# A change to a kernel

A Trainium2 kernel in raw Bass. Each change is traced through the code before it is run; then its result is given, and at the end why.

## The inputs

From the reference program:

~~~python
D_MODEL = 1024
BATCH = 1
SEQ = 512
DEPTH = 2
GRID_W = 64
CTX_LEN = 256
N_MIXERS = 2
N_ATTN_LAYERS = (DEPTH + N_MIXERS - 1) // N_MIXERS
N_RET_LAYERS = DEPTH // N_MIXERS
HEAD_DIM = 64
N_HEADS = D_MODEL // HEAD_DIM
N_KV_HEADS = N_HEADS // 4
GQA_GROUP = N_HEADS // N_KV_HEADS
WINDOW = 128
ATTN_BLOCK = 128
ATTN_PROJ = (N_HEADS + 2 * N_KV_HEADS) * HEAD_DIM
RET_HEADS = D_MODEL // 256
RET_QK_DIM = D_MODEL // RET_HEADS
RET_V_DIM = 2 * D_MODEL // RET_HEADS
RET_VWIDTH = 2 * D_MODEL
RET_CHUNK = 128
RET_PROJ = 2 * D_MODEL + 2 * RET_VWIDTH
D_FF = -(-8 * D_MODEL // (3 * 256)) * 256
ROPE_BASE = 10000.0
EPS = 1e-6
NEG_INF = -1e30
N_GROUPS = 4
GROUP_W = D_MODEL // N_GROUPS
HEADS = 4
HEAD_DIM_2 = GROUP_W // HEADS
CHUNK = 128
DIFF_QK = HEAD_DIM_2 // 2
ROT_HALF = DIFF_QK // 2
ROPE_THETA = 10000.0
Q_BLOCK = 128
D_FF_2 = 2816
G_AU, G_AV, G_BX, G_BB, G_BC, G_CF, G_DQ, G_DK, G_DV = range(9)
IN_COLS = 9 * GROUP_W
KV_COL0 = G_DK * GROUP_W
def setup_inputs(seed=0):
    out = dict(first_inputs(seed))
    for name, value in second_inputs(seed + 1).items():
        if name != "x":
            out[name + "_2"] = value
    return out
def setup_inputs(seed=0):
    import zlib
    import numpy as np
    out = dict(_drawn_inputs(seed))
    spreads = {}
    factors = {'norm1_g': 6.986,
     'norm2_g': 5.839,
     'attn_q_norm': 8.0,
     'attn_k_norm': 8.0,
     'attn_sink': 8.0,
     'ret_gn_g': 8.0,
     'norm1_g_2': 5.331,
     'norm2_g_2': 26.606,
     'gmlp_bs_2': 64.0,
     'lambda_q1_2': 41.89,
     'lambda_k1_2': 5.937,
     'lambda_q2_2': 119.643,
     'lambda_k2_2': 8.0,
     'subln_g_2': 200.0,
     'final_g_2': 23.787,
     'gmlp_ws_2': 2.704}
    for name, (base, spread) in spreads.items():
        noise = np.random.default_rng([zlib.crc32(name.encode()), seed]).standard_normal(out[name].shape)
        drawn = base * np.exp(spread * noise) if base else spread * noise
        out[name] = jnp.asarray(drawn.astype(out[name].dtype))
    for name, factor in factors.items():
        out[name] = (out[name] * factor).astype(out[name].dtype)
    return out
~~~

## The kernel

This version passes the check below. Parts that the changes do not touch are left out, as marked.

~~~python
from contextlib import ExitStack
import concourse.bass as bass
from concourse import mybir
import numpy as np
ALU = mybir.AluOpType
ACT = mybir.ActivationFunctionType
F32 = mybir.dt.float32
F32R = mybir.dt.float32r
BF16 = mybir.dt.bfloat16
AX = mybir.AxisListType.X
P = 128
D = 1024
KT = D // P
S = 512
# ... lines 15 to 19 left out
LAST = [len(c) - 1 for c in CHUNKS]
HALVED = (0, 2)
TAIL_AT = 4
WIDE_DOWN = (0, 4, 4, 3)
EARLY = [(3, v) for v in range(16)]
MORE = ((), (2, 5), (2, 5))
H = 512
RING = 6
Q = 384
NV = 6 * D // P
NA = 6 * D // 512
A0 = 4
EPS = 1e-6
UNIT = KT * P
ALL = ((0, S, 0), (S, T, 1))
IMG = ((0, S, 0),)
U0 = -(S + P)
# ... lines 37 to 43 stand in the diff
        self.handles, self.n = {}, {}
    def handle(self, name):
        if name not in self.handles:
            self.handles[name] = self.ctx.enter_context(self.nc.semaphore(name))
            self.n[name] = 0
        return self.handles[name]
    def up(self, name, event, by=1):
        h = self.handle(name)
        self.n[name] += by
        self.values[name, event] = self.n[name]
        return h, by
# ... lines 55 to 60 stand in the diff
    return (3 if ch == 0 else 0) if l in HALVED else CHUNKS[l][ch]
def halves_order(l, ch):
    js = range(plain(l, ch), CHUNKS[l][ch])
    out = []
    for j in js:
        if j == js[0]:
            out += [(j, 1), (j, 2), (j, 6), (j, 7), (j, 5)]
        elif j < js[-1]:
            out += [(j, 1), (j - 1, 3), (j - 1, 4), (j, 6), (j, 7), (j, 2), (j, 5)]
        else:
            out += [(j, 1), (j - 1, 3), (j - 1, 4), (j, 6), (j, 7), (j, 5), (j, 2), (j, 4), (j, 3)]
    return out
def side(l, j, nj):
    return (nj - 1 - j) % 2 if l in HALVED else 0
def plan_units():
    units, first = [], {}
# ... lines 77 to 97 left out
        self.keys, self.place, self.before, self.pairs = [], {}, {}, []
# ... lines 99 to 144 left out
        self.before[key] = max(held)[1] if held else None
# ... lines 146 to 160 left out
class Memory:
    def __init__(self, nc, ctx, W):
# ... lines 163 to 165 left out
        self.X = t("X", [P, KT, T])
# ... lines 167 to 177 left out
        self.CAC = t("CAC", [P, 2, KT, 32])
        self.CIN = t("CIN", [P, 2, KT, 2])
# ... lines 180 to 182 left out
        self.ONE = t("ONE", [P, P])
        self.EPSC = t("EPSC", [P, 1])
        self.LG = t("LG", [P, 8])
        self.CW = t("CW", [P, 2, FT, 3])
        self.FG = t("FG", [P, KT])
        self.PS = [ctx.enter_context(nc.psum_tensor(f"PS{b}", [P, 1024], F32)) for b in range(4)]
        self.LT = [self.MOD[:, 3, 4 * i:4 * i + 4, :].rearrange("p a b -> p (a b)") for i in range(4)]
# ... lines 190 to 200 left out
    def tile(self, name, shape, dt=F32):
        n = 2 if dt == BF16 else 4
        for s in shape[1:]:
            n *= s
        out = self.nc.alloc_sbuf_tensor_at(name, shape, dt, offset=self.top)
# ... lines 206 to 221 left out
    def first_ada(self, stage):
        self.AR0 = []
        for i, at in enumerate(FIRST_ADA):
            self.top = stage + at
            self.AR0.append(self.tile(f"AR0{i}", [P, 4, 512]))
        self.top = stage + FIRST_ADA[1] + 4 * 2048
        self.EV0 = self.tile("EV0", [P, 512])
    def feed_forward(self):
        t, stage = self.tile, self.top
        self.WK = [t(f"WK{i}", [P, T]) for i in range(4)]
# ... lines 232 to 380 left out
def square_place(M, tag, k):
    return M.SQ4[k - 4] if tag == "1b" else M.WK[k % 2]
# ... lines 383 to 393 left out
    return M.NORM[tag in ("1a", "2a", "3a", "final")][:2]
# ... lines 395 to 398 left out
    return M.NORM[tag in ("1a", "2a", "3a", "final")][2][(KT * g + k) % 5][:, 0:b - a]
# ... lines 400 to 457 left out
                at["up", ch, j] = tiles
# ... lines 459 to 468 left out
def tensor_program(PE, M, on, FIRST):
    PS, HH, HL, WH, WL = M.PS, M.HH, M.HL, M.hi, M.lo
    def product(u, dst, src, nk, segs, after=None, ready=None, between=None):
# ... lines 472 to 474 left out
        hi, lo = src
# ... lines 476 to 509 left out
    def product_tail(u, src, nk, tag, after):
        hi, lo = src
# ... lines 512 to 522 left out
    def mean_part(tag, g, i):
        a, b, _ = groups(tag)[g]
        left = KT - alone(tag)
        PE.wait_ge(*(on("squared", (tag, alone(tag) + i - 1, g)) if i else on("square_summed", piece(tag, alone(tag) - 1, g))))
        t = square_place(M, tag, alone(tag) + i - 1)[:, a:b] if i else M.WK[2][:, a:b]
        mm = PE.matmul(mean_place(PS, tag)[:, a:b], M.ONE[:, :], t, start=(i == 0), stop=(i == left))
# ... lines 529 to 563 left out
                    mm.then_inc(*on.up("product", u + v))
    def product_rows(u, nk, k0, width, tiles, dst, first, last, ready=None, paired=False, event=None, between=None, done=True):
        PE.wait_ge(*on("w_lo", u))
        for at in range(nk * len(tiles)):
            if between:
                between(at)
            k, m = (at // len(tiles), tiles[at % len(tiles)]) if ready else (at % nk, tiles[at // nk])
            if ready and m == tiles[0]:
                PE.wait_ge(*on(ready[0], (*ready[1:], k0 + k)))
            for i, (h, w) in enumerate(((HH, WH), (HH, WL), (HL, WH))):
                mm = PE.matmul(dst(m), h[:, k0 + k, m * P:(m + 1) * P], w(u)[:, k * width:(k + 1) * width],
                               start=(first and k == 0 and i == 0 and not (paired and m % 2)),
                               stop=(last and k == nk - 1 and i == 2 and not (paired and m % 2 == 0)))
            if event and k == nk - 1 and event(m):
                mm.then_inc(*on.up(*event(m)))
        if done:
# ... lines 580 to 586 stand in the diff
                mm = PE.matmul(M.acc[32 * q:32 * q + 32, :], M.CAC[:, l // 2, 4 * half + q, :], buf[half][:, q, :],
                               start=(half == 0), stop=(half == 1))
            mm.then_inc(*on.up("ada_sum", (l, nb, half)))
    def ada_turn(l, nb, ev):
        PE.wait_ge(*on("ada_copied", (l, nb)))
        for s in range(4):
            c = FIRST_PARTS[nb] * 8 + 2 * s
            mm = PE.matmul(M.tr[:, c:c + 2], ev[:, s * P:(s + 1) * P], M.SEL[:, :],
                           start=True, stop=True)
        mm.then_inc(*on.up("ada_turned", (l, nb)))
    def before_part(l, nb):
        return (l, nb - 1) if nb else (l - 1, NA - 1) if l else None
    def first_mean_square():
# ... lines 600 to 609 stand in the diff
        if k == 2:
            ada_turn(0, 2, M.EV0)
            first_part(3)
        if k == 3:
            ada_turn(0, 3, M.EV0)
    def project(l, segs, between=None):
        u = FIRST["out", l]
        if l == 0:
            PE.wait_ge(*on("o_lo", (5, 1)))
        if l:
            product_pair(u, PS, segs, ("mix_lo", l), between)
        for n in range(2 * (l > 0), KT - 2):
            product(u + n, PS[n % 2], (HH, HL), KT, segs, ("x_out", (l, n - 2)) if n > 1 else None)
        product_tail(u + KT - 2, (HH, HL), KT, f"{l}b", [("x_out", (l, n)) for n in (KT - 4, KT - 3)])
    def halves(l, ch):
        up, nj, c0 = FIRST["up", l, ch], CHUNKS[l][ch], start(l, ch)
# ... lines 626 to 714 left out
    def context_mean(k):
        if k == 5:
            PE.wait_ge(*on("context_squared", 0))
            PE.matmul(mean_place(PS, "2a")[:, S:T], M.ONE[:, :], M.WK[2][:, S:T], start=True, stop=True).then_inc(
                *on.up("mean_square", ("2a", 0)))
    def attention():
        u = FIRST["qkv"]
        buf = (flat(M.aV, 0, 8).rearrange("p (a n) -> p a n", a=4), M.aAR)
# ... lines 723 to 728 left out
        def beside(p, at, squares_at, turn_at):
            if at == squares_at and p != 1:
                square_sum(p)
            if at == turn_at and p > 1:
                ada_turn(0, A0 + QK[p], M.aKF)
        product_pair(u, PS, ALL, ("h_lo", "0a", 0), beside_first)
        for p in range(2, 10):
# ... lines 736 to 740 left out
            ada_sum(0, A0 + QK[p], buf, (0, A0 + QK[p] - 1))
        for half in range(2):
# ... lines 743 to 746 left out
        for step in range(HEADS + LAG + 2):
# ... lines 748 to 871 left out
    def mixers(l):
# ... lines 873 to 946 left out
        for step in range(len(heads) + 3):
# ... lines 948 to 975 left out
            else:
                fourier(step - 6 * pace)
            j = step - 2
            if 0 <= j < len(heads):
                PE.wait_ge(*on("d_prob", (l, j)))
                PE.wait_ge(*(on("d_turned", (l, j - 1)) if j else on("dv_copied", (l, 1))))
                if j > 3 and j % 4 == 0:
                    PE.wait_ge(*on("d_out", (l, heads[j - 4][0])))
                for m in range(heads[j][2]):
                    mm = PE.transpose(PS[2][:, m * P:(m + 1) * P], M.dP[0][j % 3][:, m * P:(m + 1) * P], M.dID[:, :])
                mm.then_inc(*on.up("d_transposed", (l, j)))
        def square_sums(k):
            for t in range(2 if k == 2 else 0):
                PE.wait_ge(*on("o_squared", (l, t)))
                PE.wait_ge(*(on("mix_lo", (l, 5)) if t else on("d_out", (l, heads[-1][0]))))
                for a, b, _ in segs:
# ... lines 992 to 999 stand in the diff
    attention()
    project(0, ALL)
    feed_forward(0)
    retention()
    feed_forward(1)
    for l in (2, 3):
        project(l, segments(l), mixers(l))
        feed_forward(l)
    for i in range(2):
        mean_part("final", 1, i)
def scalar_program(AC, M, on, FIRST, W):
    PS, X, HH, MOD = M.PS, M.X, M.HH, M.MOD
    COPY, SQUARE, IDENT, EXP = ACT.Copy, ACT.Square, ACT.Identity, ACT.Exp
    def refill(place):
        for u in W.batch.get(place, ()):
            refill_one(u)
# ... lines 1016 to 1026 left out
    def ada_copy(l, nb, ev):
        AC.wait_ge(*on("ada_sum", (l, nb, 1)))
        if nb:
            AC.wait_ge(*on("ada_turned", (l, nb - 1)))
        AC.activation(ev, M.acc, COPY).then_inc(*on.up("ada_copied", (l, nb)))
    def rsqrt(tag, dst, var, tmp, ready):
        AC.wait_ge(*on(*ready))
        AC.activation(dst, var, ACT.Abs_reciprocal_sqrt, bias=M.EPSC[:, 0:1]).then_inc(*on.up("rsqrt", tag))
        AC.wait_ge(*on("rsqrt", tag))
        AC.activation(tmp, dst, SQUARE, scale=0.5 ** 0.5).then_inc(*on.up("rsqrt_half", tag))
    def square(tag, k, n):
        AC.activation(M.WK[k % 2][:, 0:n], X[:, k, 0:n], SQUARE).then_inc(*on.up("squared", (tag, k)))
# ... lines 1039 to 1043 left out
    def first_norm():
        for k in range(KT):
# ... lines 1046 to 1052 left out
            for a, b, j in ALL:
                i = AC.activation(t[:, a:b], t[:, a:b], IDENT, bias=MOD[:, 0, k, j:j + 1], scale=M.SCL[:, 0, 0, k, j:j + 1])
# ... lines 1055 to 1057 left out
    def tail_square(tag, k, g):
# ... lines 1059 to 1061 left out
        AC.activation(square_place(M, tag, k)[:, a:b], X[:, k, a:b], SQUARE).then_inc(*on.up("squared", (tag, k, g)))
# ... lines 1063 to 1140 left out
    def turned_high(l, n):
        AC.wait_ge(*on("t_raw", (l, n)))
        if n == 3:
            AC.wait_ge(*on("product", FIRST["up", l, 0] + 2 * plain(l, 0) - 1))
            dst, src = HH[:, 0:4, Q:T], M.TF[:, 4:8, 0:Q]
        else:
            dst, src = M.XH[:, n], M.X2[:, :, :] if n == 1 else M.XF[:, n]
        AC.activation(dst, src, COPY).then_inc(*on.up("t_hi", (l, n)))
    def halves(l, ch, ada):
        up, nj, c0 = FIRST["up", l, ch], CHUNKS[l][ch], start(l, ch)
# ... lines 1151 to 1154 left out
        def place(j):
            s = side(l, j, nj)
            return M.WK[2 * s], M.WK[2 * s + 1], half_banks(PS, s)
# ... lines 1158 to 1164 left out
        def silu(j, h):
            SG = place(j)[0][:, h * Q:h * Q + Q]
            AC.wait_ge(*on("joined", (l, c0 + j, 7 if h else 4)))
            AC.activation(SG, SG, ACT.Silu).then_inc(*on.up("gate_half", (l, c0 + j, h)))
# ... lines 1169 to 1172 left out
        def middle(j):
            AC.wait_ge(*on("joined", (l, c0 + j, 4)))
            AC.activation(PS[3][:, 0:T], place(j)[0][:, :], COPY, scale=M.CW[:, l - 2, c0 + j, 1:2]).then_inc(
                *on.up("conv_mid", (l, c0 + j)))
        def conv_silu(j):
            AC.wait_ge(*on("gate_taken_conv", (l, c0 + j)))
            AC.activation(place(j)[0][:, :], PS[3][:, 0:T], ACT.Silu).then_inc(*on.up("gate_silu", (l, c0 + j)))
# ... lines 1180 to 1182 left out
        for q, (_, _) in enumerate(order):
# ... lines 1184 to 1196 left out
            if ch == 0 and i == 1 and j == js[1]:
                AC.wait_ge(*on("cb_load", ada))
                AC.activation(M.CB[:, :, :], M.CB[:, :, :], ACT.Silu).then_inc(*on.up("cb", ada))
# ... lines 1200 to 1221 left out
    def feed_forward(l, ada, tag):
# ... lines 1223 to 1225 left out
        for ch, nj in enumerate(CHUNKS[l]):
            up, down, c0 = FIRST["up", l, ch], FIRST["down", l, ch], start(l, ch)
            for j in range(plain(l, ch)):
                jj, u, s = c0 + j, up + 2 * j, side(l, j, nj)
                SG, HF = M.WK[2 * s], M.WK[2 * s + 1]
# ... lines 1231 to 1237 left out
                if l < 2:
                    AC.activation(SG[:, 0:n], gate[:, 0:n], ACT.Silu).then_inc(*on.up("gate_taken", (l, jj)))
                else:
                    AC.activation(SG[:, 0:n], gate[:, 0:n], COPY, scale=M.CW[:, l - 2, jj, 1:2]).then_inc(*on.up("conv_mid", (l, jj)))
# ... lines 1242 to 1244 left out
                    AC.activation(SG[:, 0:n], SG[:, 0:n], ACT.Silu).then_inc(*on.up("gate_silu", (l, jj)))
                if jj == 0 and ada is not None and l not in HALVED:
                    AC.wait_ge(*on("cb_load", ada))
                    AC.activation(M.CB[:, :, :], M.CB[:, :, :], ACT.Silu).then_inc(*on.up("cb", ada))
# ... lines 1249 to 1257 left out
            if l in HALVED:
                halves(l, ch, ada)
# ... lines 1260 to 1270 left out
    def attention():
        u = FIRST["qkv"]
        def key_high(half):
            src = M.aQ[:, 6 + half, :]
            AC.wait_ge(*on("rope", 8 + half))
            AC.wait_ge(*on("rope_ctx", 8 + half))
            for g in range(2):
                own, other = slice(64 * g, 64 * g + 64), slice(64 - 64 * g, 128 - 64 * g)
                kg = M.aK[:, 2 * half + g, :, :]
                for i, (a, b) in enumerate(((0, L), (L, T))):
                    AC.activation(kg[own, 0, a:b], src[own, a:b], COPY).then_inc(*on.up("k_hi", (half, g, i)))
                    AC.activation(kg[other, 1, a:b], src[own, a:b], COPY).then_inc(*on.up("k_hi2", (half, g, i)))
        for p, n in enumerate(QK):
# ... lines 1284 to 1290 left out
            AC.activation(M.aSQ[:, :], PS[p % 2][:, 0:T], SQUARE).then_inc(*on.up("q_squared", n))
            refill(u + p + 2)
            if n < 8:
                ada_copy(0, A0 + n, M.aKF[:, 0:512])
# ... lines 1295 to 1298 left out
                AC.wait_ge(*on("k_hi2", (n - 6, 1, 1)))
            dst = M.aQ[:, n, S:T] if n < 8 else M.aQ[:, n - 2, 0:L]
            AC.activation(dst, raw[:, S:T], COPY).then_inc(*on.up("rope_ctx", n))
            if p in (3, 4):
                key_high(p - 3)
        def stack(b, g):
            own = slice(64 * g, 64 * g + 64)
            dst = M.aQS[b % 2][:].rearrange("p (t g) n -> p g t n", g=2)
            if b > 1:
                AC.wait_ge(*on("a_scores", 16 * b - 17))
            AC.activation(dst[own, g], M.aQ[own, :, b * P:(b + 1) * P], COPY).then_inc(*on.up("q_hi", (b, g)))
        AC.wait_ge(*on("rope", QK[-1]))
        for g in range(2):
            stack(0, g)
        for v in range(2):
            refill(u + 12 + v)
        for i in range(3):
# ... lines 1316 to 1321 stand in the diff
                w = len(keys(i // 16)) * P
                AC.wait_ge(*on("a_transposed", i))
                if i > 3:
                    AC.wait_ge(*on("a_values", (i - 4) // 2))
                AC.activation(M.aPT[i % 4][:, 0:w], PS[2][:, 0:w], COPY).then_inc(*on.up("a_turned", i))
            i = step
            if i < HEADS:
                b, n = i // 16, i % 16
                w = len(keys(b)) * P
                AC.wait_ge(*on("a_max", i))
                AC.wait_ge(*on("a_sink", i))
                AC.activation(M.aP[i % 4][:, 0:w + 1], M.aP[i % 4][:, 0:w + 1], EXP, bias=M.aNM[:, n:n + 1], scale=-1.0,
                              accum_out=M.aRSM[:, n:n + 1]).then_inc(*on.up("a_exp", i))
                if n in (4, 9) and b < 5:
                    stack(b + 1, n // 9)
            i = step - LAG - 3
# ... lines 1338 to 1343 left out
    def retention():
# ... lines 1345 to 1352 left out
        for h in range(4):
# ... lines 1354 to 1362 left out
            for e in range(2):
                refill(u + 6 + e)
                AC.wait_ge(*on("product", u + 4 + e))
                AC.activation(M.rG[:, e, :], bank(PS, 1 + 2 * e), ACT.Silu).then_inc(*on.up("r_gate", (h, e)))
            refill(u + 8)
            lf, lb = M.LG[:, h:h + 1], M.LG[:, h + 4:h + 5]
            AC.wait_ge(*on("r_dist", (h, 1)))
            AC.activation(M.rDC[:, :], M.rDC[:, :], EXP, scale=lf).then_inc(*on.up("r_decay_exp", (h, 0)))
            AC.activation(M.rTMP, M.rTMP, EXP, scale=lb).then_inc(*on.up("r_decay_exp", (h, 1)))
# ... lines 1372 to 1387 left out
            def gate(e):
                AC.wait_ge(*on("product", u + 8 + e))
                AC.activation(M.rG[:, e, :], bank(PS, 2 * e - 4), ACT.Silu).then_inc(*on.up("r_gate", (h, e)))
# ... lines 1391 to 1396 left out
            for e in range(4):
                AC.wait_ge(*on("r_values", (h, e)))
                AC.activation(M.rSQ[:, e, :], bank(PS, RS_BANKS[e]), SQUARE).then_inc(*on.up("r_squared", (h, e)))
# ... lines 1400 to 1426 left out
    def mixers(l):
# ... lines 1428 to 1438 left out
        for q, t in enumerate((T1, T2)):
            mm = nt // 2
            AC.activation(t[:, 0:mm * L], flat(M.AV, q * mm, (q + 1) * mm), SQUARE).then_inc(*on.up("av_squared", (l, q)))
# ... lines 1442 to 1447 left out
        for p in range(ROWS_AT):
# ... lines 1449 to 1451 left out
            if p == 5:
                AC.wait_ge(*on("lambda_dots", l))
                AC.activation(M.LAM[:, 0:2], M.LAM[:, 0:2], EXP).then_inc(*on.up("lambda_exp", l))
# ... lines 1455 to 1459 left out
        def middle(v):
            AC.wait_ge(*on("conv_product", (l, v)))
            AC.activation(T2[:, 0:n], T1[:, 0:n], COPY, scale=M.SW[:, v, 1:2]).then_inc(*on.up("sconv_mid", (l, v)))
# ... lines 1463 to 1491 left out
        for step in range(len(heads) + 3):
# ... lines 1493 to 1507 left out
            if j < len(heads):
                w = heads[j][2] * P
                for mp in range(2):
                    p = M.dP[mp][j % (3 - mp)][:, 0:w]
                    AC.wait_ge(*on("d_max", (l, j, mp)))
                    AC.activation(p, p, EXP, bias=M.dNM[:, j % 4, mp:mp + 1], scale=-1.0,
                                  accum_out=M.dRL[:, j % 4, mp:mp + 1]).then_inc(*on.up("d_exp", (l, j, mp)))
            if step < 6 * pace and step % pace == pace - 1:
                z_copy(ROWS_AT + step // pace)
            if step in (2 * pace + 1, 5 * pace + 1):
                middle(step // (3 * pace))
            if step >= 6 * pace:
                fourier(step - 6 * pace)
        N = [*M.dP[0], M.dP[1][0]]
        AC.wait_ge(*on("d_out", (l, heads[-1][0])))
        for t in range(2):
            AC.activation(N[t][:, 0:n], M.OD[:, t, 0:n], SQUARE).then_inc(*on.up("o_squared", (l, t)))
        for t in range(2):
            rsqrt(("o", l, t), N[2 + t][:, 0:n], PS[2 + t][:, 0:n], N[t][:, 0:n], ("o_square_sum", (l, t)))
# ... lines 1527 to 1543 stand in the diff
    refill(1)
    ada_copy(0, 1, M.EV0[:, :])
    first_norm()
    attention()
    project(0, "0b", T)
    norm("0b", 0, 1, lambda v, g: ("x_out", (0, KT - 2 + v, g)), FIRST["up", 0, 0])
    feed_forward(0, 1, "1a")
    norm("1a", 1, 0, lambda v, g: ("x_down", (0, LAST[0], KT - 2 + v, g)), FIRST["ret"])
    retention()
    norm("1b", 1, 1, lambda v, g: ("r_out", (3, 2 + v, g)), FIRST["up", 1, 0])
    feed_forward(1, 2, "2a")
    norm_image(FIRST["zin", 2])
    for l in (2, 3):
        n = segments(l)[-1][1]
        mixers(l)
        AC.wait_ge(*on("mix_lo", (l, 7)))
        project(l, f"{l}b", n)
# ... lines 1561 to 1565 left out
def vector_program(VE, M, on, FIRST, W):
    PS, X, HH, HL, MOD, SCL = M.PS, M.X, M.HH, M.HL, M.MOD, M.SCL
# ... lines 1568 to 1573 left out
    def step(ins, event):
        ins.then_inc(*on.up("step", event))
        VE.wait_ge(*on("step", event))
# ... lines 1577 to 1602 left out
    def ada_bias(l):
        VE.wait_ge(*on("ada_taken", ada_order(l - 1)[-1]))
        for j in range(2):
            n = NV if j in ada_columns(l, NV - 1) else 2 * KT
            i = VE.tensor_tensor(MOD[:, l, 0:n, j], MOD[:, l, 0:n, j], M.ADB[:, l, 0:n], ALU.add)
        step(i, ("mod", l, 0))
        scales(l, 0, 0, NV)
    def newton(tag, dst, var, tmp):
        VE.wait_ge(*on("rsqrt_half", tag))
        step(VE.scalar_tensor_tensor(tmp, var, EPS, tmp, ALU.add, ALU.mult), ("newton", tag))
        VE.scalar_tensor_tensor(dst, tmp, 1.5, dst, ALU.subtract, ALU.mult, reverse0=True).then_inc(*on.up("rms", tag))
        VE.wait_ge(*on("rms", tag))
    def first_norm():
        newton("0a", M.RI[:, 0:T], PS[2][:, 0:T], M.RS[:, 0:T])
        def scaled(k):
            if k > 4:
# ... lines 1619 to 1624 stand in the diff
                for j in range(2):
                    i = VE.tensor_tensor(MOD[:, 0, v:v + 4, j], tr[:, v:v + 4, j], M.ADB[:, 0, v:v + 4], ALU.add)
            step(i, ("mod", 0, ("first", k0)))
            for j in range(2):
                i = VE.scalar_tensor_tensor(SCL[:, 0, 0, k0:k0 + 4, j], MOD[:, 0, KT + k0:KT + k0 + 4, j], 1.0,
                                            M.GN[:, 0, 0, k0:k0 + 4], ALU.add, ALU.mult)
            step(i, ("scl", 0, ("first", k0)))
        def low(k):
            VE.wait_ge(*on("h_hi", ("0a", 0, k)))
            VE.tensor_tensor(HL[:, k, :], M.TT[k % 5][:, :], HH[:, k, :].bitcast(F32),
                             ALU.subtract).then_inc(*on.up("h_lo", ("0a", 0, k)))
        scaled(0)
        scaled(1)
        refill(0)
        refill(1)
        finish(0)
# ... lines 1641 to 1653 left out
    def scaled(tag, l, which, g, k):
# ... lines 1655 to 1659 left out
        VE.scalar_tensor_tensor(scaled_tile(M, tag, g, k), X[:, k, a:b], SCL[:, l, which, k, j:j + 1], RI[:, a:b],
# ... lines 1661 to 1729 left out
    def last_norm():
        def scale(g, tiles):
            a, b, _ = groups("final")[g]
            for k in tiles:
                VE.scalar_tensor_tensor(X[:, k, a:b], X[:, k, a:b], M.FG[:, k:k + 1], norm_tiles(M, "final")[0][:, a:b], ALU.mult,
                                        ALU.mult).then_inc(*on.up("final", (k, g)))
        update = down_tail(3, "final")
# ... lines 1737 to 1739 left out
        scale(0, range(4))
        update(0, 1)
        scale(0, range(4, KT))
        update(1, 1)
        root("final", 1)
        scale(1, range(KT))
    def down(l, ch, m, segs, src):
        VE.wait_ge(*on("product", FIRST["down", l, ch] + m))
        for a, b, j in segs:
            i = VE.scalar_tensor_tensor(X[:, m, a:b], src[:, a:b], MOD[:, l, 40 + m, j:j + 1], X[:, m, a:b], ALU.mult, ALU.add)
        i.then_inc(*on.up("x_down", (l, ch, m)))
    def down_tail(l, tag):
        def update(v, g):
# ... lines 1753 to 1755 left out
            VE.scalar_tensor_tensor(X[:, m, a:b], tail_place(PS, tag, v, g), MOD[:, l, 40 + m, j:j + 1], X[:, m, a:b],
                                    ALU.mult, ALU.add).then_inc(*on.up("x_down", (l, LAST[l], m, g)))
        return update
    def out_tail(l):
        def update(v, g):
# ... lines 1761 to 1763 left out
            VE.scalar_tensor_tensor(X[:, n, a:b], tail_place(PS, f"{l}b", v, g), MOD[:, l, 16 + n, j:j + 1], X[:, n, a:b],
                                    ALU.mult, ALU.add).then_inc(*on.up("x_out", (l, n, g)))
        return update
    def retention_tail(v, g):
        a, b, _ = groups("1b")[g]
        VE.wait_ge(*(on("product", FIRST["ret"] + 62 + v) if g else on("tail", ("1b", v))))
        for e in range(2):
            f = 4 + 2 * v + e
            i = VE.scalar_tensor_tensor(X[:, f, a:b], PS[v][:, 512 * g + L * e:512 * g + L * e + L], MOD[:, 1, 16 + f, 0:1],
                                        X[:, f, a:b], ALU.mult, ALU.add)
        i.then_inc(*on.up("r_out", (3, 2 + v, g)))
    def project(l, segs):
        u = FIRST["out", l]
        for n in range(KT - 2):
            VE.wait_ge(*on("product", u + n))
            for a, b, j in segs:
                i = VE.scalar_tensor_tensor(X[:, n, a:b], PS[n % 2][:, a:b], MOD[:, l, 16 + n, j:j + 1], X[:, n, a:b],
# ... lines 1781 to 1786 stand in the diff
        dst, a, b = ((M.XF[:, 0], M.TF[:, 0:4, Q:T], M.TF[:, 0:4, 0:Q]), (M.X2[:, :, :], M.TF[:, 4:8, Q:T], M.XF[:, 0]),
                     (M.XF[:, 2], M.TF[:, 4:8, Q:T], M.TF[:, 0:4, Q:T]),
                     (M.TF[:, 4:8, 0:Q], M.TF[:, 4:8, 0:Q], M.X2[:, :, :]))[n]
        if n in (1, 3):
            VE.wait_ge(*on("t_raw", (l, n // 2)))
        VE.tensor_tensor(dst, a, b, ALU.subtract).then_inc(*on.up("t_raw", (l, n)))
    def turned_low(l, n):
        VE.wait_ge(*on("t_hi", (l, n)))
        if n == 3:
            dst, src, hi = HL[:, 0:4, Q:T], M.TF[:, 4:8, 0:Q], HH[:, 0:4, Q:T]
        else:
            dst, src, hi = M.XL[:, n], M.X2[:, :, :] if n == 1 else M.XF[:, n], M.XH[:, n]
        VE.tensor_tensor(dst, src, hi.bitcast(F32), ALU.subtract).then_inc(*on.up("t_lo", (l, n)))
    def weight_sum(u, i):
        up, gate, SF, before = M.WR[u % 3], M.WR[(u + 1) % 3], M.SF, W.pair_before[u]
        if before is not None and i != 7:
# ... lines 1803 to 1814 left out
    def halves(l, ch, ada):
        up, nj, c0 = FIRST["up", l, ch], CHUNKS[l][ch], start(l, ch)
# ... lines 1817 to 1821 left out
        def place(j):
            s = side(l, j, nj)
            return M.WK[2 * s], M.WK[2 * s + 1], half_banks(PS, s)
# ... lines 1825 to 1865 left out
        for q in range(len(order)):
# ... lines 1867 to 1906 left out
            if i == 1 and ("up", ch, j) in slots:
                if ch == 0:
                    VE.wait_ge(*on("cb", ada))
                ada_tiles(l, slots["up", ch, j])
# ... lines 1911 to 1922 left out
    def feed_forward(l, ada):
        segs = segments(l)
        n = segs[-1][1]
        slots = ada_slots(l) if ada is not None else {}
        for ch, nj in enumerate(CHUNKS[l]):
            up, first, c0 = FIRST["up", l, ch], FIRST["down", l, ch], start(l, ch)
            for j in range(plain(l, ch)):
                jj, u, s = c0 + j, up + 2 * j, side(l, j, nj)
                SG, HF = M.WK[2 * s], M.WK[2 * s + 1]
# ... lines 1932 to 1946 left out
                if ada is not None and l not in HALVED:
                    if jj == 0:
                        VE.wait_ge(*on("cb", ada))
                    ada_tiles(l, slots["up", ch, j][:1])
# ... lines 1951 to 1972 left out
                if ada is not None and l not in HALVED:
                    ada_tiles(l, slots["up", ch, j][1:])
            if l in HALVED:
                halves(l, ch, ada)
            for m in range(KT if ch < LAST[l] else KT - 1 if l == 1 else KT - 2):
# ... lines 1978 to 1991 left out
                if ada is not None:
                    ada_tiles(l, slots.get(("down", ch, m), ()))
                if ada is not None and ch == LAST[l] and m == 0:
                    ada_bias(ada)
    def attention():
        u = FIRST["qkv"]
        VE.wait_ge(*on("table", "attention"))
        def key_low(half):
            src = M.aQ[:, 6 + half, :]
            for g in range(2):
                own, other = slice(64 * g, 64 * g + 64), slice(64 - 64 * g, 128 - 64 * g)
                kg = M.aK[:, 2 * half + g, :, :]
                for i, (a, b) in enumerate(((0, L), (L, T))):
                    hi = kg[own, 0, a:b].bitcast(F32)
                    VE.wait_ge(*on("k_hi", (half, g, i)))
                    VE.tensor_tensor(kg[own, 1, a:b], src[own, a:b], hi, ALU.subtract)
                    VE.tensor_tensor(kg[other, 0, a:b], src[own, a:b], hi, ALU.subtract).then_inc(*on.up("k_lo", (half, g, i)))
# ... lines 2009 to 2020 left out
            if n in (6, 7):
                VE.wait_ge(*on("k_hi2", (n - 6, 1, 1)))
                VE.wait_ge(*on("k_lo", (n - 6, 1, 1)))
            dst = M.aQ[:, n, 0:S] if n < 8 else M.aQ[:, n - 2, L:T]
            VE.tensor_tensor(dst, raw[:, 0:S], M.aT2[:, :], ALU.add).then_inc(*on.up("rope", n))
            if p in (3, 4):
                key_low(p - 3)
        def stack(b, g):
            own, other = slice(64 * g, 64 * g + 64), slice(64 - 64 * g, 128 - 64 * g)
            dst = M.aQS[b % 2][:].rearrange("p (t g) n -> p g t n", g=2)
            VE.wait_ge(*on("q_hi", (b, g)))
            VE.tensor_tensor(dst[other, g], M.aQ[own, :, b * P:(b + 1) * P], dst[own, g].bitcast(F32),
                             ALU.subtract).then_inc(*on.up("q_stacked", (b, g)))
        VE.wait_ge(*on("rope", QK[-1]))
        for g in range(2):
            stack(0, g)
        ada_finish(0, 2, 4 * A0, NV)
# ... lines 2038 to 2043 stand in the diff
        VE.wait_ge(*on("aSK", 0))
        for at in range(HEADS + LAG + 5):
            i = at
            if i < HEADS:
                b, n = i // 16, i % 16
                w = len(keys(b)) * P
                VE.wait_ge(*on("a_scores", i))
                m0 = P if b == 0 or b > 3 else 0
                if i > 3:
                    VE.wait_ge(*on("a_transposed", i - 4))
                VE.tensor_tensor_reduce(M.aP[i % 4][:, 0:w], PS[n % 2][:, 0:w], M.aMK[:, m0:m0 + w], -0.125,
                                        M.aSK[:, n:n + 1], ALU.add, ALU.min, M.aNM[:, n:n + 1]).then_inc(*on.up("a_max", i))
            i = at - 1
            if 0 <= i < HEADS:
                b, n = i // 16, i % 16
                w = len(keys(b)) * P
                VE.wait_ge(*on("a_exp", i))
# ... lines 2061 to 2073 left out
    def retention():
# ... lines 2075 to 2096 left out
        for h in range(4):
# ... lines 2098 to 2189 left out
            for n in range(4 if h < 3 else 2):
                half = n % 2
                VE.wait_ge(*on("product", o + n))
                for v in range(2):
                    f = 2 * n + v
                    i = VE.scalar_tensor_tensor(X[:, f, 0:S], PS[half][:, 512 * v:512 * v + 512], MOD[:, 1, 16 + f, 0:1],
                                                X[:, f, 0:S], ALU.mult, ALU.add)
                i.then_inc(*on.up("r_out", (h, n)))
                refill(o + 2 + n)
    def mixers(l):
# ... lines 2200 to 2225 left out
            VE.tensor_scalar(LAM[:, 2:3], LAM[:, 2:3], lam0, -1.0, ALU.add, ALU.mult).then_inc(*on.up("step", ("lambda", l, 2)))
            VE.tensor_scalar(M.SLG[:, :], M.SLG[:, :], 1.0 - lam0, None, ALU.mult).then_inc(*on.up("step", ("subln", l)))
# ... lines 2228 to 2281 left out
        def low(k, a, b, src, event):
            VE.wait_ge(*on("mix_hi", event))
            VE.tensor_tensor(HL[:, k, a:b], src, HH[:, k, a:b].bitcast(F32), ALU.subtract).then_inc(*on.up("mix_lo", event))
# ... lines 2285 to 2315 left out
                step(VE.reciprocal(sums, sums), ("d_sum", l, j))
                VE.tensor_tensor(sums[:, 1:2], sums[:, 1:2], LAM[:, 2:3], ALU.mult)
                step(VE.tensor_scalar(p0[:, 0:w], p0[:, 0:w], sums[:, 0:1], None, ALU.mult), ("d_first", l, j))
                VE.scalar_tensor_tensor(p0[:, 0:w], p1[:, 0:w], sums[:, 1:2], p0[:, 0:w], ALU.mult,
                                        ALU.add).then_inc(*on.up("d_prob", (l, j)))
            if 0 < at <= 6 * pace and at % pace == 0:
                refill(u + mix_place(ROWS_AT + at // pace - 1) + 2)
            for v in range(2):
                if at in (pace * (3 * v + 2), pace * (3 * v + 2) + 2):
                    conv(v, (at - pace * (3 * v + 2)) // 2)
                if at == pace * (3 * v + 3):
                    conv(v, 2)
            fourier(at - 6 * pace)
        N = [*M.dP[0], M.dP[1][0]]
        for t in range(2):
            newton(("o", l, t), N[2 + t][:, 0:n], PS[2 + t][:, 0:n], N[t][:, 0:n])
            VE.scalar_tensor_tensor(M.OD[:, t, 0:n], M.OD[:, t, 0:n], M.SLG[:, 0:1], N[2 + t][:, 0:n],
# ... lines 2333 to 2343 stand in the diff
        step(VE.tensor_tensor(s1, s1, z, ALU.mult), "log2")
        step(VE.tensor_tensor(s2, s1, s1, ALU.mult), "log3")
        step(VE.tensor_scalar(series, s2, 1.0 / 17, 1.0 / 15, ALU.mult, ALU.add), "log4")
        for n in (13, 11, 9, 7, 5, 3, 1):
            step(VE.tensor_tensor(series, series, s2, ALU.mult), ("log5", n))
            step(VE.tensor_scalar(series, series, 1.0 / n, None, ALU.add), ("log6", n))
        step(VE.tensor_tensor(series, series, s1, ALU.mult), "log7")
        step(VE.tensor_scalar(LG, LG, 0.0, None, ALU.min), "log8")
        step(VE.scalar_tensor_tensor(LG, series, -2.0, LG, ALU.mult, ALU.add), "log9")
# ... lines 2353 to 2360 stand in the diff
    norm("0b", 0, 1, out_tail(0), FIRST["up", 0, 0])
    feed_forward(0, 1)
    norm("1a", 1, 0, down_tail(0, "1a"), FIRST["ret"])
    retention()
    norm("1b", 1, 1, retention_tail, FIRST["up", 1, 0])
    feed_forward(1, 2)
    norm_image(FIRST["zin", 2])
    for l in (2, 3):
        mixers(l)
        project(l, segments(l))
        norm(f"{l}b", l, 1, out_tail(l), FIRST["up", l, 0])
        feed_forward(l, 3 if l == 2 else None)
        if l == 2:
            norm("3a", 3, 0, down_tail(2, "3a"), FIRST["zin", 3])
    last_norm()
def pool_program(PO, M, on, dram):
    X, WK = M.X, M.WK
    def squares(tag, n):
        PO.memset(WK[2][:, 0:n], 0.0).then_inc(*on.up("square_summed", (tag, -1)))
# ... lines 2380 to 2383 left out
        for event, a, b, k in pieces:
            PO.wait_ge(*on("squared", event))
            PO.wait_ge(*on("square_summed", done))
            PO.tensor_tensor(WK[2][:, a:b], WK[2][:, a:b], WK[k % 2][:, a:b], ALU.add).then_inc(*on.up("square_summed", event))
            done = event
    def modulation(f, n):
        order = ada_order(f)
        if n == 0:
            PO.dma_start(flat(M.CB, 0, 2), dram["cb"][min((f + 1) // 2, 1)]).then_inc(*on.up("cb_load", f + 1, 16))
        if n > 1:
            PO.wait_ge(*on("ada_taken", order[n - 2]))
        l, v = order[n]
        PO.dma_start(M.AT[n % 2][:, :], dram["adat"][l - 1, v]).then_inc(*on.up(f"mod_load{n % 2}", (l, v), 16))
    def feed_forward(l):
        PO.wait_ge(*(on("t_lo", (l, 3)) if l in HALVED else on("h_lo", (f"{l}b", 1, KT - 1))))
        for n in range(len(ada_order(l))):
            modulation(l, n)
    def context_square(k):
        SUM = WK[2][:, S:T]
        if k == 0:
            PO.wait_ge(*on("x_load", 1))
            PO.tensor_tensor(SUM, X[:, 0, S:T], X[:, 0, S:T], ALU.mult).then_inc(*on.up("context_step", 0))
            return
        t = WK[k % 2][:, S:T]
        if k > 2:
            PO.wait_ge(*on("context_step", (k - 2, 1)))
        PO.tensor_tensor(t, X[:, k, S:T], X[:, k, S:T], ALU.mult).then_inc(*on.up("context_step", (k, 0)))
        PO.wait_ge(*on("context_step", (k, 0)))
        i = PO.tensor_tensor(SUM, SUM, t, ALU.add)
        i.then_inc(*(on.up("context_step", (k, 1)) if k < KT - 1 else on.up("context_squared", 0)))
    def attention():
        PO.wait_ge(*on("aSK", 0))
        for i in range(HEADS):
            w, n = len(keys(i // 16)) * P, i % 16
            if i > 3:
                PO.wait_ge(*on("a_transposed", i - 4))
            PO.tensor_copy(M.aP[i % 4][:, w:w + 1], M.aSK[:, n:n + 1]).then_inc(*on.up("a_sink", i))
    for t, name in ((M.CIN, "cin"), (M.SEL, "sel"), (M.LG, "decay"), (M.ADB, "adb"), (M.GN, "gn"), (M.FG, "finalg"), (M.CW, "ffnconv")):
# ... lines 2422 to 2428 stand in the diff
    feed_forward(0)
    PO.wait_ge(*on("d_lo", (0, LAST[0], CHUNKS[0][-1] - 1)))
    squares("1a", T)
    PO.wait_ge(*on("y_lo", (3, 3)))
    squares("1b", S)
    for n in range(len(ada_order(1))):
        modulation(1, n)
        if 8 <= n < 16:
            context_square(n - 8)
    PO.wait_ge(*on("d_lo", (1, LAST[1], CHUNKS[1][-1] - 1)))
    squares("2a", S)
    for l in (2, 3):
        segs = segments(l)
        PO.wait_ge(*on("mix_lo", (l, 7)))
        squares(f"{l}b", segs[-1][1])
        if l == 2:
            feed_forward(2)
        PO.wait_ge(*on("d_lo", (l, LAST[l], CHUNKS[l][-1] - 1)))
        squares("3a" if l == 2 else "final", segs[-1][1])
def sync_program(SP, M, on, FIRST, W, dram, out):
    def load(u):
        if u >= len(W.units):
            return
        tensor, i, n = W.units[u]
        if u > 2:
            for use in W.last_uses(u - 3):
                SP.wait_ge(*on(*use))
        SP.dma_start(M.WR[u % 3][:, 0:n], dram[tensor][i]).then_inc(*on.up(f"load{u % 3}", u, 16))
    def ada(l, nb, half, buf, after=None):
# ... lines 2458 to 2464 stand in the diff
    def feed_forward(l):
        for ch in range(len(CHUNKS[l])):
            for u in range(FIRST["up", l, ch], FIRST["down", l, ch] + KT):
                load(u + 3)
    xt = dram["xt"].rearrange("p (k t) -> p k t", k=KT)
    for q in range(4):
        SP.dma_start(M.X[:, 2 * q:2 * q + 2, :], xt[:, 2 * q:2 * q + 2, :]).then_inc(*on.up(f"x_load{q}", 0, 16))
# ... lines 2472 to 2479 stand in the diff
                        (M.aQG[:, :], dram["qkgain"])))
    u = FIRST["qkv"]
    buf = (M.aV[:, :, :].rearrange("p (a b) n -> p a (b n)", b=2), M.aAR[:, :, :])
    for n in range(12):
        part = {0: 0}.get(n, n - 2 if 2 < n < 10 else None)
        if part is not None:
            for half in range(2):
                ada(0, A0 + part, half, buf, (0, A0 + part - 1))
        if n == 0:
            load(2)
        load(u + n + 3)
    SP.wait_ge(*on("rope", QK[-1]))
    SP.wait_ge(*on("rope_ctx", QK[-1]))
    SP.wait_ge(*on("ada_sum", (0, NA - 1, 1)))
    for t, src in ((M.aSK[:, :], dram["sink"]), (M.aMK[:, 0:P], dram["mask"][:, 3 * P:4 * P]),
                   (M.aMK[:, 4 * P:5 * P], dram["mask"][:, 5 * P:6 * P])):
        SP.dma_start(t, src).then_inc(*on.up("mask", 0, 16))
# ... lines 2497 to 2503 left out
    for h in range(4):
        for n in range(16):
            if n == 2:
# ... lines 2507 to 2512 left out
                if h == 1:
                    SP.wait_ge(*on("h_lo", ("1a", 1, KT - 1)))
                    SP.dma_start(M.X[:, :, S:T], dram["xc2"].rearrange("p (k t) -> p k t", k=KT)).then_inc(*on.up("x_load", 1, 16))
# ... lines 2516 to 2545 left out
    for g, (a, b, _) in enumerate(groups("final")):
        for k in range(KT):
            SP.wait_ge(*on("final", (k, g)))
            SP.dma_start(out[k][:, a:b], M.X[:, k, a:b]).then_inc(*on.up("stored", 0, 16))
# ... lines 2550 to 2552 left out
    half = dim // 4
# ... lines 2554 to 2559 left out
def layout(x):
    f = np.float32
    a = {k: np.asarray(v) for k, v in x.items()}
    def cols(v):
        v = v.reshape(*v.shape[:-1], -1, P)
# ... lines 2565 to 2568 left out
    cin = np.stack([np.stack([a["c"][0], a["c_ctx"]], 0), np.stack([a["c_2"][0], a["c_ctx_2"]], 0)], 0)
    d["cin"] = cin.reshape(2, 2, KT, P).transpose(3, 0, 2, 1).reshape(P, -1)
# ... lines 2571 to 2574 left out
    sel = np.zeros((P, 2), f)
    for q in range(4):
        for j in range(2):
            sel[32 * q + j, j] = 1
    d["sel"] = sel
    w = np.concatenate([a["ada_w"], a["w_ada_2"]], 0)
    d["ada"] = w[0].reshape(2, 4, P, 12, 512).transpose(3, 0, 2, 1, 4)[FIRST_PARTS].reshape(24, P, 4, 512)
# ... lines 2582 to 2584 left out
    def units(w, kt):
        n = w.shape[1] // P
# ... lines 2587 to 2677 left out
def kernel(**inputs):
# ... lines 2679 to 2681 left out
    nc = program({k: v.shape for k, v in arrays.items()},
# ... lines 2683 to 2686 left out
~~~

## The check

Each version is built for the chip and then run in the instruction-level simulator with its race detector on. The run must end, and the outputs must be finite and agree with the reference within bounds. A version can fail by a data race, a semaphore race, a deadlock, NaN or inf, wrong values, a read of memory that it has not written, or a refusal by the build. The simulator fills memory that was never written with NaN and refuses most reads of bytes that still belong to an earlier tile.

## Change 1, to the kernel above

~~~diff
--- before.py
+++ after.py
@@ -37,7 +37,7 @@
 NU = L + S - U0
 NB = 5 * P + 1
 FIRST_PARTS = [0, 2, 1, *range(3, NA)]
-FIRST_ADA = (30720, 38912, 63488, 87584)
+FIRST_ADA = (30720, 38912, 49152, 57344, 65536, 73728, 87584, 95776)
 class Signals:
     def __init__(self, nc, ctx, values, final):
         self.nc, self.ctx, self.values, self.final = nc, ctx, values, final
@@ -55,6 +55,8 @@
     def __call__(self, name, event):
         v = self.values[name, event] if self.final else self.values.get((name, event), 1)
         return self.handle(name), v
+def ada_slot(nb, half):
+    return 2 * (nb if nb < A0 else nb % 2) + half
 def start(l, ch):
     return sum(CHUNKS[l][:ch])
 def plain(l, ch):
@@ -580,7 +582,7 @@
             mm.then_inc(*on.up("product", u))
     def ada_sum(l, nb, buf, before):
         for half in range(2):
-            PE.wait_ge(*on(f"ada_load{2 * (nb % 2) + half}", (l, nb)))
+            PE.wait_ge(*on(f"ada_load{ada_slot(nb, half)}", (l, nb)))
             if half == 0 and before is not None:
                 PE.wait_ge(*on("ada_copied", before))
             for q in range(4):
@@ -600,10 +602,10 @@
         for k in range(KT):
             PE.wait_ge(*on("squared", ("0a", k)))
             for a, b, _ in ALL:
-                mm = PE.matmul(PS[2][:, a:b], M.ONE[:, :], M.WK[k % 3][:, a:b], start=(k == 0), stop=(k == KT - 1))
+                mm = PE.matmul(PS[2][:, a:b], M.ONE[:, :], M.WK[k % 4][:, a:b], start=(k == 0), stop=(k == KT - 1))
             mm.then_inc(*on.up("x_square_sum", k))
     def first_part(nb):
-        ada_sum(0, nb, M.AR0[2 * (nb % 2):2 * (nb % 2) + 2], before_part(0, nb))
+        ada_sum(0, nb, M.AR0[2 * nb:2 * nb + 2], before_part(0, nb))
     def beside_first(k):
         if k == 1:
             first_part(2)
@@ -992,8 +994,9 @@
                     mm = PE.matmul(PS[2 + t][:, a:b], M.dBD[:, :], (M.dP[0][0], M.dP[0][1])[t][:, a:b], start=True, stop=True)
                 mm.then_inc(*on.up("o_square_sum", (l, t)))
         return square_sums
+    PE.wait_ge(*on("c_zero", 0))
+    first_mean_square()
     PE.wait_ge(*on("c_ready", 0))
-    first_mean_square()
     for nb in range(2):
         first_part(nb)
         ada_turn(0, nb, M.EV0)
@@ -1316,6 +1319,8 @@
             AC.wait_ge(*(on("v_rows", i) if i < 2 else on("product", u + 11)))
             a = (2, 4, 0)[i]
             AC.activation(flat(M.aV, a, a + 2), bank(PS, V_PLACES[i]), COPY).then_inc(*on.up("aV", i))
+        AC.wait_ge(*on("step", "abs"))
+        AC.activation(M.LT[0], M.LT[1], EXP, scale=-1.0).then_inc(*on.up("decay_exp", 0))
         for step in range(HEADS + LAG + 4):
             i = step - LAG
             if 0 <= i < HEADS:
@@ -1527,17 +1532,15 @@
         for t in range(2):
             AC.wait_ge(*on("o_scaled", (l, t)))
             AC.activation(HH[:, 6 + t, 0:n], M.OD[:, t, 0:n], COPY).then_inc(*on.up("mix_hi", (l, 6 + t)))
-    AC.wait_ge(*on("c_zero", 0))
-    AC.wait_ge(*on("small", 0))
-    AC.activation(M.CAC[:, :, :, 0:2], M.CIN[:, :, :, :], ACT.Silu).then_inc(*on.up("c_ready", 0))
-    AC.wait_ge(*on("step", "abs"))
-    AC.activation(M.LT[0], M.LT[1], EXP, scale=-1.0).then_inc(*on.up("decay_exp", 0))
     for k in range(KT):
         if k % 2 == 0:
             AC.wait_ge(*on(f"x_load{k // 2}", 0))
-        if k > 2:
-            AC.wait_ge(*on("x_square_sum", k - 3))
-        AC.activation(M.WK[k % 3][:, :], X[:, k, :], SQUARE).then_inc(*on.up("squared", ("0a", k)))
+        if k > 3:
+            AC.wait_ge(*on("x_square_sum", k - 4))
+        AC.activation(M.WK[k % 4][:, :], X[:, k, :], SQUARE).then_inc(*on.up("squared", ("0a", k)))
+    AC.wait_ge(*on("c_zero", 0))
+    AC.wait_ge(*on("c_load", 0))
+    AC.activation(M.CAC[:, :, :, 0:2], M.CIN[:, :, :, :], ACT.Silu).then_inc(*on.up("c_ready", 0))
     rsqrt("0a", M.RI[:, 0:T], PS[2][:, 0:T], M.RS[:, 0:T], ("x_square_sum", KT - 1))
     ada_copy(0, 0, M.EV0[:, :])
     refill(0)
@@ -1619,6 +1622,7 @@
                 VE.wait_ge(*on("h_lo", ("0a", 0, k - 5)))
             VE.tensor_tensor(M.TT[k % 5][:, :], X[:, k, :], M.RI[:, :], ALU.mult).then_inc(*on.up("h_scaled", ("0a", 0, k)))
         def finish(k0):
+            VE.wait_ge(*on("small", 0))
             VE.wait_ge(*on("ada_turned", (0, 1 + k0 // 2)))
             tr = M.tr.rearrange("p (v j) -> p v j", j=2)
             for v in (k0, KT + k0):
@@ -1781,6 +1785,8 @@
                                             ALU.mult, ALU.add)
             i.then_inc(*on.up("x_out", (l, n)))
             refill(u + n + 2)
+            if l == 0 and n == 1:
+                log_sigmoid()
     def turned(l, n):
         tag = f"{l}b"
         VE.wait_ge(*on("h_whole", (tag, 1, 3 if n == 0 else KT - 1)))
@@ -2038,6 +2044,7 @@
         for v in range(2):
             refill(u + 12 + v)
         VE.wait_ge(*on("rope_ctx", QK[-1]))
+        log_sigmoid_abs()
         VE.memset(M.aMK[:, P:4 * P], 0.0)
         VE.wait_ge(*on("mask", 0))
         VE.tensor_scalar(M.aSK[:, :], M.aSK[:, :], -1.0, None, ALU.mult).then_inc(*on.up("aSK", 0))
@@ -2333,11 +2340,13 @@
                                     ALU.mult, ALU.mult).then_inc(*on.up("o_scaled", (l, t)))
         for t in range(2):
             low(6 + t, 0, n, M.OD[:, t, 0:n], (l, 6 + t))
+    def log_sigmoid_abs():
+        s1, LG = M.LT[1], M.LG[:, :]
+        step(VE.tensor_scalar(s1, LG, -1.0, None, ALU.mult), "neg")
+        step(VE.tensor_tensor(s1, s1, LG, ALU.max), "abs")
     def log_sigmoid():
         z, s1, s2, series = M.LT
         LG = M.LG[:, :]
-        step(VE.tensor_scalar(s1, LG, -1.0, None, ALU.mult), "neg")
-        step(VE.tensor_tensor(s1, s1, LG, ALU.max), "abs")
         VE.wait_ge(*on("decay_exp", 0))
         step(VE.tensor_scalar(s1, z, 2.0, None, ALU.add), "log0")
         step(VE.reciprocal(s1, s1), "log1")
@@ -2353,8 +2362,6 @@
     VE.memset(M.ONE[:, :], 1.0 / D)
     VE.memset(M.EPSC[:, :], EPS)
     VE.memset(M.CAC[:, :, :, :], 0.0).then_inc(*on.up("c_zero", 0))
-    VE.wait_ge(*on("small", 0))
-    log_sigmoid()
     first_norm()
     attention()
     project(0, ALL)
@@ -2422,7 +2429,8 @@
         ap = t[:, :] if len(t.shape) == 2 else t[:].rearrange(
             {3: "p a b -> p (a b)", 4: "p a b c -> p (a b c)"}[len(t.shape)])
         src = dram[name]
-        PO.dma_start(ap, src if len(src.shape) == 2 else src.rearrange("p a b c -> p (a b c)")).then_inc(*on.up("small", 0, 16))
+        PO.dma_start(ap, src if len(src.shape) == 2 else src.rearrange("p a b c -> p (a b c)")).then_inc(
+            *on.up("c_load" if name in ("cin", "sel") else "small", 0, 16))
     attention()
     PO.wait_ge(*on("o_lo", (5, 1)))
     squares("0b", T)
@@ -2458,7 +2466,7 @@
         if after is not None:
             SP.wait_ge(*on("ada_sum", (*after, half)))
         SP.dma_start(buf[half], dram["ada"][(nb + l * NA) * 2 + half]).then_inc(
-            *on.up(f"ada_load{2 * (nb % 2) + half}", (l, nb), 16))
+            *on.up(f"ada_load{ada_slot(nb, half)}", (l, nb), 16))
     def table(name, loads):
         for t, src in loads:
             SP.dma_start(t, src).then_inc(*on.up("table", name, 16))
@@ -2472,8 +2480,8 @@
     buf = [t[:, :, :] for t in M.AR0]
     for nb in range(A0):
         for half in range(2):
-            ada(0, nb, half, buf[2 * (nb % 2):2 * (nb % 2) + 2], (0, nb - 2) if nb > 1 else None)
-        if nb == 0:
+            ada(0, nb, half, buf[2 * nb:2 * nb + 2])
+        if nb == 1:
             load(0)
             load(1)
     table("attention", ((M.aCOS[:, :], dram["cos64"]), (M.aSIN[:, :], dram["sin64"]), (M.aBD[:, :], dram["bd64"]),
~~~

### Trace

1. Hunks in order.
- `FIRST_ADA` grows from 4 to 8 stage offsets, so `M.AR0` has 8 tiles.
- `ada_slot(nb, half)` is new and names the semaphores `ada_load0..7`. `ada_sum` waits by it.
- `first_mean_square` reads `WK[k % 4]`, and `first_part` reads `AR0[2*nb:2*nb+2]`.
- PE waits `c_zero`, runs the mean square, then waits `c_ready`.
- ACT `decay_exp` moves into attention, behind `step "abs"`. ACT squares come first over four WK tiles, then the CAC Silu behind `c_load`.
- VE `finish` waits `small`. `log_sigmoid` runs in `project` at l=0, n=1. `log_sigmoid_abs` runs in attention, and the calls at the start go.
- Pool puts `cin` and `sel` on `c_load`.
- SP increments by `ada_slot`, drops the `after` waits for nb 0..3, and issues `load(0)`, `load(1)` at nb 1.

2. Tile bytes. Each AR0 tile is 4*512*4 = 8192 B. The spans are 30720-38912, 38912-47104, 49152-57344, 57344-65536, 65536-73728, 73728-81920, 87584-95776 and 95776-103968. EV0 sits at `stage + FIRST_ADA[1] + 4 * 2048` = 47104, 2048 B, ending at 49152. No two of these touch. The highest end rises from 95776 to 103968; `stage` is in lines left out, so the total cannot be formed.

3. Do the `table("attention")` loads hit a slot? Formerly they followed the wait on `ada_sum (0,1)`; now nothing printed precedes them except issues. The new offsets leave a hole of 87584-81920 = 5664 B. `aCOS` and `aSIN` at 512 columns take 4096 B, leaving 1568 = 3*512 + 32, which fits `aBD`, two more 128-column tables and a small `aQG`. The addresses are in lines left out; the arithmetic is consistent with a hole kept for them, not a proof.

4. Do other writers reach the wider slots before PE reads them? The first norm writes `WK`, `TT`, `RI`, `RS`, HH and HL. `beside_first` runs `first_part(2)` at k=1 and `first_part(3)` at k=2, inside the first QKV `product_pair`. ACT and VE write `aQ`, `aSQ` and `aKF` only after a `product` event of that pair. That event's matmul follows both sums in PE order, and the Trainium skill (TensorE page) states that matmuls start and complete in program order. Those writes are ordered.

5. The next SP loads: `ada(0, A0 + 0, half, buf, (0, 3))` waits `ada_sum (0,3,half)`. Half 1 into `aAR` waits for the last first-part matmul, so every slot is free. Half 0 into `aV` waits only half 0, while half 1 may still read slot 7 at 95776. Formerly half 1 of nb 3 read 87584. Whether `aV` lies over 95776-103968 is in lines left out; no printed line places it there. All lower slots are finished by that wait.

6. Load semaphores. nb 0..3 give `ada_slot` 0..7, each rising once to 16. nb 4 uses 0 and 1, going to 32; it is issued after `ada_sum (0,3,half)`, which follows PE's wait for nb 0. nb 5 uses 2 and 3, behind `ada_sum (0,4,half)`. No two loads are in flight on one semaphore, and PE and SP use the same function. All eight first loads write distinct tiles, so dropping `after` is sound.

7. k=0..3 write WK0..3 without an `x_square_sum` wait; k=4 waits `x_square_sum 0` and writes WK0; k=7 waits `x_square_sum 3` and writes WK3. PE reads `WK[k % 4]` after `squared (0a, k)`. Could WK3 at stage+9216 share bytes with `RI`, `RS` or `TT`? `rsqrt` waits `x_square_sum` 7, and `scaled` comes after `newton`, so even then it closes. Later Pool work on WK2 starts after `o_lo (5,1)`.

8. Constants. VE memsets ONE, EPSC, then CAC with `c_zero`. PE waits `c_zero` before reading ONE; ACT waits it before `rsqrt` reads EPSC. The wait for `c_load` reaches 32, covering `cin` and `sel`. PE reads CAC and SEL only after `c_ready`, which ACT raises after `c_load`. So SEL in `ada_turn` is ordered through ACT.

9. `small` is now five DMAs, 80. Its first readers are ADB and GN in `finish(0)`, directly behind the new wait. LG is read on VE in `log_sigmoid_abs`, later on that queue. FG, CW and the later ADB reads on VE also follow. ACT reads LG in retention behind `r_dist (h,1)` from VE, and CW in layers 2 and 3, far downstream of VE events. Every lost direct wait is covered.

10. Deadlock at start? PE's mean square needs ACT squares and `c_zero`; ACT squares need X loads and PE sums. ACT then gives `c_ready` with no PE condition beyond sum 3, and `rsqrt` waits sum 7, which needs only squares. PE's `c_ready` wait comes after. No cycle.

11. Deadlock at `abs`? ACT waits it after the three `aV` copies, needing `v_rows` and `product u+11`. VE before `abs` needs `rope`, `q_hi (0,g)`, the last ada turns, refills u+12 and u+13, and `rope_ctx`. ACT issues its side of all these before the `aV` loop, among it the `ada_copy` calls, the `rope_ctx` copies, `stack(0, g)` and `refill(u + 12 + v)`. VE needs no `aV` event, so the wait is met.

12. Decay data. VE writes LT[1] by `step` "neg" then "abs", each followed by its own wait. ACT reads LT[1] and writes LT[0], raising `decay_exp`. VE overwrites LT[1] only after `VE.wait_ge(*on("decay_exp", 0))`. LT occupies MOD layer 3, columns 0..15. `ada_finish(0, ...)` and the first norm write layer 0; `feed_forward(0, 1)`, with its ada tiles on VE, follows `project(0)`. So LT is live only while layer 3 is unused, and LG is final before `retention()`.

13. At n=1 in `project(0)`, `log_sigmoid` runs after the `x_out (0,1)` increment and the refill, and depends only on an ACT instruction issued in attention. It delays VE but blocks nothing. The PSUM uses keep their order: mean square in PS[2] first, then the parts.

14. Weighing: the printed waits order every moved read. The riskiest new access is the unguarded preload into eight tiles beside the tables and `aV`. The distinct spans of step 2 and the `ada_sum (0,3,half)` wait close its printed part; the addresses of the tables and `aV` and the total space stay unseen. A pass is forecast, with a race at those bytes as the remaining risk.

Verdict before the run: it passes the check (chance of passing: 82 in 100).

### Result

The version passed the check. It also gave the right result on a Trainium2 chip.

## Why change 1 passed

A near version failed with a data race:

~~~text
RaceCondition: Single-core race (core 0)
READ(SEL_64) without proper synchronization with prior op WRITE(SEL_64) that updates small to 16, but this READ only waited on small >= 0. The prior op is SDMA packets on SWDGE queue 0 (qPoolDynamic) engines 0,1,2,3,4,5,6,7,8,9,10,11,12,13,14,15 (#1 on engine 0).
Prior Instruction I-31079 :  PL DMACopy out=[dt.float32@SEL_64_set:[[2, 128], [1, 2]]] in=[dt.float32@in_sel_set:[[2, 128], [1, 2]]] queue=qPoolDynamic mode=Copy oob_is_err=True cce_op=AluOpType.bypass single_packet=False ant_dge_precooked=False  update:S[small]+=16
[cut]
~~~

From that version to this one:

~~~diff
--- before.py
+++ after.py
@@ -2431,5 +2431,5 @@
         src = dram[name]
         PO.dma_start(ap, src if len(src.shape) == 2 else src.rearrange("p a b c -> p (a b c)")).then_inc(
-            *on.up("c_load" if name == "cin" else "small", 0, 16))
+            *on.up("c_load" if name in ("cin", "sel") else "small", 0, 16))
     attention()
     PO.wait_ge(*on("o_lo", (5, 1)))
~~~

The easiest place to break was `SEL`. Before the change, ACT waited on `small`, which covered all seven Pool loads, before raising `c_ready`. The change drops that wait and moves VE's own `small` wait from the start of its program into `finish`, where it comes before an `ada_turned` wait. The first `ada_turn` calls on PE read `M.SEL[:, :]` with no wait on anything that VE raises after that wait, so their only route to the load is through ACT's wait before `c_ready`.

This version puts `cin` and `sel` on `c_load`. ACT's `AC.wait_ge(*on("c_load", 0))` therefore means 32, both loads complete, before `c_ready`; PE waits `c_ready` before `first_part` and `ada_turn`. The Trainium skill (DMA page) says only the full count means that the data has landed.

The near version had `"c_load" if name == "cin" else "small"`. Its message shows the `SEL_64` DMA raising `small` to 16 and a read that "only waited on small >= 0". The message does not name the reader; it is likely the matmul in `ada_turn`. The rule, from the message, is that each reader must be ordered behind the load's completion, here by a chain of waits back to the load's own increment.

The other moved reads also hold. `ADB` and `GN` follow `VE.wait_ge(*on("small", 0))`, and `log_sigmoid_abs` reads `LG` later on that same engine. The eight `AR0` slots span distinct bytes, and `ada_slot` gives their first loads separate semaphores.

The trace in hindsight. The forecast was right. Step 8 decided it: it followed `SEL` through `c_load` at 32 and `c_ready`, the very link whose absence failed the near version. Step 9's count also holds: five loads remain on `small`, for 80.



Step 3 rested on table addresses in lines left out, step 5 on the place of `aV`, and step 2 left the space total open. The pass settles that the build found space and that the race detector found no conflict at those bytes in this run. The correct chip result agrees, but does not prove every schedule safe. Step 14 ranked the preload into eight tiles as the riskiest access; the near version's run shows that the semaphore split for `SEL` was a real break point too.

To carry over. When a semaphore shared by several loads is split so that one consumer can start early, list every tensor read downstream of that consumer's signal, on other engines too, and check that each one's load is on the semaphore still waited for.
